# A change to a kernel

A Trainium2 kernel in raw Bass. Each change is traced through the code before it is run; then its result is given, and at the end why.

## The inputs

From the reference program:

~~~python
D_MODEL = 1024
BATCH = 1
SEQ = 256
DEPTH = 2
HEAD_DIM = 64
ROPE_DIM = HEAD_DIM // 4
ROPE_THETA = 500000.0
Q_BLOCK = 128
FOX_HEADS = D_MODEL // (2 * HEAD_DIM)
NSA_HEADS = D_MODEL // (2 * HEAD_DIM)
NSA_KV_GROUPS = 2
NSA_HPG = NSA_HEADS // NSA_KV_GROUPS
CMP_BLOCK = 32
CMP_STRIDE = 16
CMP_HIDDEN = 2 * HEAD_DIM
SLC_BLOCK = 64
SLC_TOPK = 16
WINDOW = 512
DIFF_HEADS = D_MODEL // (2 * HEAD_DIM)
MEM_TOKENS = 256
MEM_HEADS = 4
D_FF = 256 * math.ceil(8 * D_MODEL / 3 / 256)
N_EVEN = (DEPTH + 1) // 2
N_ODD = DEPTH // 2
RMS_EPS = 1e-6
FOX_W = FOX_HEADS * HEAD_DIM
NSA_W = NSA_HEADS * HEAD_DIM
NSA_KV_W = NSA_KV_GROUPS * HEAD_DIM
EVEN_SPLITS = (FOX_W, FOX_W, FOX_W, FOX_HEADS, NSA_W) + (NSA_KV_W,) * 6 + (3 * NSA_HEADS,)
EVEN_IN = sum(EVEN_SPLITS)
MIX_W = FOX_W + NSA_W
DIFF_QK_W = DIFF_HEADS * 2 * HEAD_DIM
DIFF_V_W = DIFF_HEADS * 2 * HEAD_DIM
ODD_IN = 2 * DIFF_QK_W + DIFF_V_W
MEM_W = MEM_HEADS * HEAD_DIM
GRID_W = 64
EPS = 1e-6
NA_HEADS = 8
def setup_inputs(seed=0):
    out = dict(first_inputs(seed))
    for name, value in second_inputs(seed + 1).items():
        if name != "x":
            out[name + "_2"] = value
    return out
def setup_inputs(seed=0):
    import zlib
    import numpy as np
    out = dict(_drawn_inputs(seed))
    spreads = {}
    factors = {'ev_cmp_pos_k': 8.0,
     'ev_cmp_pos_v': 3.152,
     'od_subln_g': 4.622,
     'ffn1_norm_2': 4.678,
     'na_q_norm_2': 8.0,
     'na_k_norm_2': 8.0,
     'na_rpb_2': 26.411,
     'gla_gf_bias_2': 55.808,
     'gla_gb_bias_2': 57.512,
     'gla_out_norm_2': 7.679,
     'mla_cq_norm_2': 8.0,
     'mla_ckv_norm_2': 6.295,
     'mla_q_norm_2': 8.0,
     'mla_k_norm_2': 8.0,
     'ffn2_norm_2': 4.799,
     'gla_gf_up_2': 8.0,
     'gla_gb_up_2': 8.0}
    for name, (base, spread) in spreads.items():
        noise = np.random.default_rng([zlib.crc32(name.encode()), seed]).standard_normal(out[name].shape)
        drawn = base * np.exp(spread * noise) if base else spread * noise
        out[name] = __import__('jax').numpy.asarray(drawn.astype(out[name].dtype))
    for name, factor in factors.items():
        out[name] = (out[name] * factor).astype(out[name].dtype)
    return out
~~~

## The kernel

This version passes the check below. Parts that the changes do not touch are left out, as marked.

~~~python
import itertools
import math
from collections import namedtuple
from contextlib import ExitStack
import numpy as np
import concourse.bass as bass
from concourse import mybir
F32 = mybir.dt.float32
F32R = mybir.dt.float32r
BF16 = mybir.dt.bfloat16
I32 = mybir.dt.int32
ALU = mybir.AluOpType
ACT = mybir.ActivationFunctionType
AX = mybir.AxisListType
P = 128
T = 256
TT = T // P
D = 1024
KD = D // P
# ... lines 20 to 28 left out
NC = (T - CMP_BLOCK) // CMP_STRIDE + 1
D_FF = 2816
# ... lines 31 to 43 left out
GRID_W = 64
NA_H = 8
# ... lines 46 to 68 left out
TBL_W = TBL_HI - TBL_LO
SLOT = 2048
RAW_SLOTS = 6
# ... lines 72 to 77 stand in the diff
    p = np.arange(P)
    t = np.arange(T)
    parts = {}
# ... lines 81 to 102 left out
    half = MLA_ROPE // 2
# ... lines 104 to 115 left out
        arrays.append(np.concatenate(cols, axis=1))
# ... lines 117 to 152 left out
    def up(self, k=1):
        self.n += k
        return self.sem, k
    def now(self):
        return self.sem, self.n
Marks = namedtuple("Marks", "pe act dve pool")
Norm = namedtuple("Norm", "turn split rest")
class Bank:
# ... lines 161 to 164 left out
        self.drained = start
# ... lines 166 to 169 left out
    def drained(self, mark):
# ... lines 171 to 185 left out
class Unit:
    def __init__(self, shape, parts, split=True):
        self.shape, self.parts, self.split = shape, parts, split
        self.used = self.landed = None
        self.whole = self.own = False
# ... lines 191 to 196 stand in the diff
    units = []
    nk = W.shape[0] // P
    for c, n in chunks:
# ... lines 200 to 202 left out
        for k0 in range(0, nk, kk):
# ... lines 204 to 206 left out
def memory_units(wk, wv):
    units = []
    for k0 in range(0, KD, KD // 2):
        src = [w[k0 * P:(k0 + KD // 2) * P, :].rearrange("(k p) n -> p k n", p=P) for w in (wk, wv)]
        units.append(Unit((KD // 2, 2 * MEM_H * HD), lambda v, src=src: [
            (v[:, :, 0:MEM_H * HD], src[0]), (v[:, :, MEM_H * HD:2 * MEM_H * HD], src[1])]))
# ... lines 213 to 234 stand in the diff
            later = memory_units(a["ca_wk"][1], a["ca_wv"][1])
            units += memory_units(a["ca_wk"][0], a["ca_wv"][0]) + later[0:1]
            for m in "kv":
# ... lines 238 to 241 left out
        else:
            units += gemm_units(a["od_w_in"][0], DIFF_CHUNKS)
            units += half_units(a["od_w_out"][0], 0) + half_units(a["od_w_out"][0], KD // 2)
        units += gemm_units(a["ca_wq"][l], chunked(MEM_H * HD))
# ... lines 246 to 256 stand in the diff
        units += gates[1][:half] + gemm_units(a["mla_w_uq_2"][l], MLA_CHUNKS) + gates[1][half:]
# ... lines 258 to 265 stand in the diff
        place = {"next": -(-nc.sbuf_base // 32) * 32}
        def sb(name, shape, dt=F32, over=None):
            size = -(-int(np.prod(shape[1:])) * (2 if dt is BF16 else 4) // 32) * 32
# ... lines 269 to 279 left out
        h_hi = sb("h_hi", [P, KD, T], F32R)
        h_lo = sb("h_lo", [P, KD, T], F32R)
        hT2 = sb("hT2", [P, KD, T])
        o_buf = sb("o_buf", [P, TT, D])
        early = sb("early", [P, a["early"].shape[1]], over=("o_buf", 0))
        sq = sb("sq", [P, TT, D])
        z = sb("z", [P, TT, ZC["gates"]])
        FF_N = 2 * TT * FF_CHUNK
        ff_hid = sb("ff_hid", [P, 2, TT, FF_CHUNK], over=("z", 0))
        ff_silu = sb("ff_silu", [P, 2, TT, FF_CHUNK], over=("z", FF_N))
# ... lines 290 to 292 left out
        qT = sb("qT", [P, KD, T])
        kT = sb("kT", [P, KD, T])
        cq_hi = sb("cq_hi", [P, 2, T], F32R, over=("z", 768))
        cq_lo = sb("cq_lo", [P, 2, T], F32R, over=("z", ZC["gates"] + 768))
        y_hi = sb("y_hi", [P, KD // 2, T], F32R, over=("hT2", 0))
# ... lines 298 to 303 stand in the diff
        gain = sb("gain", [P, TT, D])
        oT_hi = sb("oT_hi", [P, KD // 2, T], F32R, over=("o_buf", D))
        oT_lo = sb("oT_lo", [P, KD // 2, T], F32R)
# ... lines 307 to 314 left out
        up = sb("up", [GLA_RANK + 1, 2, T])
# ... lines 316 to 327 left out
        pe_did = signal("pe_did")
        act_did = signal("act_did")
        dve_did = signal("dve_did")
# ... lines 331 to 334 left out
        more_landed = signal("more_landed")
        late_landed = signal("late_landed")
        gain_landed = [signal(f"gain_landed{i}") for i in range(4)]
# ... lines 338 to 344 stand in the diff
            u.slot, u.before = n % HI_SLOTS, rounds[n - HI_SLOTS] if n >= HI_SLOTS else None
        banks = [Bank(ctx.enter_context(nc.psum_tensor(f"bank{i}", [P, 512], F32)), dve_did.now()) for i in range(8)]
        turn = {"evac": 0, "gain": 0, "taken": 0, "loaded": 0, "parted": 0,
                "normed": [pool_did.now()] * TT, "under way": iter(()), "gentle": False, "steps": 0, "lag": LAG}
        own_units = [u for u in units if u.own]
        block = ctx.enter_context(nc.Block())
        def C(name, shape=None, rows_=P):
# ... lines 352 to 354 left out
        ident = C("ident")
# ... lines 356 to 363 left out
        def fill(n=1):
            while n > 0 and fillers:
                if next(fillers[0], None) is None:
                    fillers.pop(0)
                    continue
                n -= 1
                turn["steps"] += 1
# ... lines 371 to 385 stand in the diff
            u.asked = turn["steps"]
        def part(i, pieces=1):
            u = split_units[i]
            n = u.shape[0] * u.shape[1]
            hi = own_hi[:, 0:n] if u.own else w_hi[:, u.slot, 0:n]
            u.hi = hi.rearrange("p (a b) -> p a b", a=u.shape[0])
            raw_, lo_ = (v.rearrange("p a b -> p (a b)") for v in (u.raw, u.lo))
            def low(cs, rounded):
# ... lines 394 to 399 stand in the diff
                u.pieces.append((cs.stop, u.parted))
            behind = None
            for p0 in range(0, n, n // pieces):
                cs = slice(p0, p0 + n // pieces)
                @block.scalar
                def _(act):
                    act.wait_ge(*u.landed)
# ... lines 407 to 411 left out
                    elif u.before is not None:
                        act.wait_ge(*u.before.used)
                    act.copy(hi[:, cs], raw_[:, cs]).then_inc(*act_did.up())
# ... lines 415 to 423 left out
        def load_first(n):
            for _ in range(n):
# ... lines 426 to 436 stand in the diff
                return True
            if u.before.used is None:
# ... lines 439 to 445 left out
                turn["loaded"] += 1
        def prepare_steps(pieces=1):
# ... lines 448 to 454 stand in the diff
                    pass
        def trickle(n=1):
# ... lines 457 to 460 left out
        def take(ahead=True, pieces=1):
# ... lines 462 to 474 left out
        def to_T(nblk, src, dst, width=P, scale=None, group=2, dst_lo=None, ready=None, fills=0, after=None,
                 times=None):
# ... lines 477 to 481 left out
        def to_T_steps(groups, nblk, src, dst, width=P, scale=None, group=2, dst_lo=None, ready=None, after=None,
                       times=None):
            before = marks() if after is None else after
            for b0 in range(0, nblk, group):
# ... lines 486 to 525 left out
                def _(act):
# ... lines 527 to 533 left out
                    elif scale is None:
                        act.copy(dst(b0, n), ps).then_inc(*act_did.up())
# ... lines 536 to 545 left out
                def _(dve):
                    dve.wait_ge(*act_did.now())
                    if scale is None:
                        dve.tensor_tensor(dst_lo(b0, n), ps, dst(b0, n).bitcast(F32),
                                          ALU.subtract).then_inc(*dve_did.up())
                    else:
                        for b in range(n):
                            dve.scalar_tensor_tensor(dst_lo(b0 + b, 1), ps[:, b:b + 1, :], scale(b0 + b),
                                                     dst(b0 + b, 1).bitcast(F32), ALU.mult,
                                                     ALU.subtract).then_inc(*dve_did.up())
# ... lines 556 to 562 left out
        def unit_steps(h, k0, u, nk, c, n, pair, there, evac, at=None):
# ... lines 564 to 566 left out
        def tile_steps(tt, h, k0, u, nk, c, n, pair, there, evac, at=None):
# ... lines 568 to 571 left out
            for ka in range(0, kk, step):
                last = ka + step == kk
                @block.tensor
                def _(pe):
                    if there is not None and (ka == 0 or there(k0 + ka + step) is not there(k0 + ka)):
                        turned = there(k0 + ka + step)
# ... lines 578 to 601 left out
        def gemm_steps(h, nk, chunks, evac, ready, by_block=False):
            if isinstance(ready, Marks):
                ready = Ready([ready], nk)
            for c, n in chunks:
                pair = [next_bank() for _ in range(TT)]
# ... lines 607 to 634 left out
        def gemm_by_tile(h, nk, chunks, evac, ready):
            whole = []
            for at, (c, n) in enumerate(chunks):
                pair = banks[4 + 2 * at:6 + 2 * at]
# ... lines 639 to 646 left out
        def gemm(h, nk, chunks, evac, ready=None):
# ... lines 648 to 685 left out
            def _(dve):
                if squared is not None:
                    dve.wait_ge(*squared)
                dve.wait_ge(*dve_did.now())
                dve.tensor_scalar(dst, dst, scale, eps, ALU.mult, ALU.add).then_inc(*dve_did.up())
            @block.gpsimd
            def _(pool):
                pool.wait_ge(*dve_did.now())
                pool.tensor_tensor(dst, dst, C("minus_half")[:, 0:n], ALU.pow).then_inc(*pool_did.up())
# ... lines 695 to 731 left out
        def scale_heads(dst, src, r, heads):
            w = src.shape[3]
            def part(eng, tt):
                return eng.tensor_tensor(dst[:, tt], src[:, tt],
                                         r[:, tt * heads:(tt + 1) * heads].unsqueeze(2).broadcast_to([P, heads, w]),
                                         ALU.mult)
# ... lines 738 to 755 left out
        def attention(groups, pT, after=None, plan=None):
# ... lines 757 to 766 left out
            def scores(i):
# ... lines 768 to 772 left out
                def _(pe):
# ... lines 774 to 784 left out
                    for tt in range(TT):
                        pairs = [g["qk"](j, tt) for j in range(2)]
                        for m in range(len(pairs[0])):
                            for j in range(2):
                                l, r = pairs[j][m]
                                mm = pe.matmul(tile(i, j, tt), l, r, start=(m == 0 and (tt == 0 or not masked)),
# ... lines 791 to 795 left out
                    if masked:
                        for j in range(2):
                            w = g["mask"].shape[2]
                            mm = pe.matmul(diagonal(i, j) if w == P else view(i, j)[:, :, 0:w], bf_ident[:, :], g["mask"],
# ... lines 800 to 872 left out
            def normed(i):
# ... lines 874 to 876 left out
                sums, recip = js[:, 8:12], js[:, 12:16]
# ... lines 878 to 900 left out
            def turned(i):
# ... lines 902 to 904 left out
                for j in range(2):
                    bank = next_bank()
                    @block.tensor
                    def _(pe):
                        pe.wait_ge(*bank.drained)
                        pe.wait_ge(*s["normed"][j])
# ... lines 911 to 916 left out
            def copied(i):
# ... lines 918 to 920 left out
                def _(act):
                    act.wait_ge(*s["turned"][0])
                    act.copy(pT[0:kw, 0, 0:w], s["tbanks"][0].t[0:kw, 0:w]).then_inc(*act_did.up())
                s["tbanks"][0].drained = act_did.now()
                @block.vector
                def _(dve):
                    dve.wait_ge(*s["turned"][1])
                    dve.tensor_copy(pT[0:kw, 1, 0:w], s["tbanks"][1].t[0:kw, 0:w]).then_inc(*dve_did.up())
                s["tbanks"][1].drained = dve_did.now()
            def summed(i):
                g, s = groups[i], st[i]
                kw = g["kw"]
                first = g.get("first", True)
# ... lines 934 to 970 left out
                if g["by"] == "rows":
                    @block.scalar
                    def _(act):
                        act.wait_ge(*full)
                        act.copy(g["out"], bank.t[:, 0:TT * P].rearrange("p (t w) -> p t w", t=TT)).then_inc(*act_did.up())
                    bank.drained = act_did.now()
                    return
                hi, lo = g["out"]
                w = T if g["by"] == "halves" else 2 * T
                @block.scalar
                def _(act):
                    act.wait_ge(*full)
                    act.copy(hi, bank.t[:, 0:w]).then_inc(*act_did.up())
                @block.vector
                def _(dve):
                    dve.wait_ge(*act_did.now())
                    dve.tensor_tensor(lo, bank.t[:, 0:w], hi.bitcast(F32), ALU.subtract).then_inc(*dve_did.up())
# ... lines 988 to 991 left out
            def begin(i):
# ... lines 993 to 1024 left out
        def ffn(ready, r, finish, following=None):
            before = marks()
            NF = D_FF // FF_CHUNK
# ... lines 1028 to 1033 stand in the diff
                def _(pe):
                    if k0 == 0:
                        for tt in tiles:
                            pe.wait_ge(*pair[c % 2][tt].drained)
                    pe.wait_ge(*u.parted)
# ... lines 1039 to 1050 left out
            def hidden(c, tiles=range(TT)):
                full = pe_did.now()
                for tt in tiles:
                    bank = pair[c % 2][tt]
                    @block.scalar
                    def _(act):
                        act.wait_ge(*full)
                        if c >= 2:
                            act.wait_ge(*hid_done[(c - 2, tt)])
                        elif c == 0:
                            act.wait_ge(*before.dve)
                            act.wait_ge(*turn["normed"][tt])
# ... lines 1063 to 1065 left out
                    def _(dve):
                        dve.wait_ge(*act_did.now())
                        dve.wait_ge(*turn["normed"][tt])
                        if c >= 2:
                            dve.wait_ge(*turned[c - 2])
# ... lines 1071 to 1078 stand in the diff
                    for b in range(KB):
                        for tt in range(TT):
                            m = pe.transpose(bank.t[:, (b * TT + tt) * P:(b * TT + tt + 1) * P],
                                             ff_hid[:, c % 2, tt, b * P:(b + 1) * P], ident)
                    m.then_inc(*pe_did.up())
# ... lines 1084 to 1086 left out
                def _(act):
                    act.wait_ge(*turned[c])
                    if c >= 2:
                        act.wait_ge(*down_done[c - 2])
                    act.copy(ff_hi[:, c % 2, :, :], ps).then_inc(*act_did.up())
                @block.vector
                def _(dve):
                    dve.wait_ge(*act_did.now())
                    dve.tensor_tensor(ff_lo[:, c % 2, :, :], ps, ff_hi[:, c % 2, :, :].bitcast(F32),
                                      ALU.subtract).then_inc(*dve_did.up())
                split[c] = bank.drained = dve_did.now()
            def down(c, u, blocks=range(KB)):
                @block.tensor
                def _(pe):
# ... lines 1101 to 1103 left out
                    pe.wait_ge(*split[c])
                    pe.wait_ge(*u.parted)
                    for b in blocks:
                        for tt in range(TT):
                            ts_ = slice(tt * P, (tt + 1) * P)
                            for half in range(2):
                                m = three_products(pe, acc[tt * 2 + half].t[:, :], ff_hi[:, c % 2, b, ts_],
                                                   ff_lo[:, c % 2, b, ts_], u, b, slice(half * 512, (half + 1) * 512),
                                                   c == 0 and b == 0, c == NF - 1 and b == KB - 1)
                    m.then_inc(*pe_did.up())
# ... lines 1114 to 1119 stand in the diff
                def _(pe):
                    pe.wait_ge(*split[NF - 1])
                    pe.wait_ge(*u.parted)
# ... lines 1123 to 1130 left out
            first = [take(ahead=False), take(ahead=False)]
            for tt in range(TT):
                gate_up(0, first[0], 0, [tt])
                if tt == 0:
                    ready.later(banks[4:8])
# ... lines 1136 to 1156 stand in the diff
                    for done in [last_down(u, tt, half) for half in range(2)]:
                        finish(*done)
                return None
# ... lines 1160 to 1180 left out
        def add_half(tt, c, n, bank, full):
            @block.vector
            def _(dve):
                dve.wait_ge(*full)
                dve.wait_ge(*squares_read["x"])
                xs = x[:, tt, c:c + n]
                dve.scalar_tensor_tensor(xs, bank.t[:, :], 0.5, xs, ALU.mult, ALU.add).then_inc(*dve_did.up())
# ... lines 1188 to 1190 left out
        def begin_norm(src, col, r):
# ... lines 1192 to 1208 left out
            def split_half(tt, half, full, at_):
                ts_ = slice(tt * P, (tt + 1) * P)
                for q in (2 * half, 2 * half + 1):
# ... lines 1212 to 1220 left out
                    def _(dve):
                        dve.wait_ge(*act_did.now())
                        for b in range(2):
                            dve.scalar_tensor_tensor(h_lo[:, k0 + b, ts_], bank.t[:, b * P:(b + 1) * P], gains[b],
                                                     h_hi[:, k0 + b, ts_].bitcast(F32), ALU.mult,
                                                     ALU.subtract).then_inc(*dve_did.up())
# ... lines 1227 to 1238 left out
            first = {}
            def turn_first():
                first["full"], first["at"] = turn_tile(0, banks[0:4])
# ... lines 1242 to 1271 left out
        def load_gain(src):
# ... lines 1273 to 1275 left out
            def _(sp):
                sp.wait_ge(*gain_used[g])
                sp.dma_start(gain[:, g, :], src.partition_broadcast(P)).then_inc(*gain_landed[g].up(16))
# ... lines 1279 to 1281 left out
        class Sublayer:
# ... lines 1283 to 1285 left out
            def leave(self, tt, c, n, bank, full):
# ... lines 1287 to 1304 left out
                def end():
# ... lines 1306 to 1309 left out
            def summed(self, tt):
                @block.vector
                def _(dve):
                    dve.wait_ge(*self.squared)
                    dve.scalar_tensor_tensor(stat[:, 60 + tt:61 + tt], stat[:, 56 + tt:57 + tt], EPS,
                                             stat[:, 58 + tt:59 + tt], ALU.add, ALU.add).then_inc(*dve_did.up())
                @block.gpsimd
                def _(pool):
                    pool.wait_ge(*dve_did.now())
                    pool.tensor_tensor(stat[:, 60 + tt:61 + tt], stat[:, 60 + tt:61 + tt], C("minus_half")[:, 0:1],
                                       ALU.pow).then_inc(*pool_did.up())
                self.powered[tt] = pool_did.now()
            def multiply(self, tt, c, bank, squared):
                gv, landed, _ = self.gain
# ... lines 1324 to 1344 left out
        def blocks_of(hi, lo, n, first=0):
# ... lines 1346 to 1358 left out
        def _(sp):
            sp.dma_start(x[:, 0, :], a["x"][0, 0:P, :]).then_inc(*const_landed.up(16))
        landed = const_landed.now()
        load_first(1)
        @block.sync
        def _(sp):
            sp.dma_start(x[:, 1, :], a["x"][0, P:T, :]).then_inc(*second_landed.up(16))
# ... lines 1366 to 1368 left out
        def _(sp):
            sp.dma_start(const[:, FIRST:CONST_N], a["const"][:, FIRST:CONST_N]).then_inc(*more_landed.up(16))
        load_first(2)
        @block.sync
        def _(sp):
            sp.dma_start(early[:, :], a["early"]).then_inc(*late_landed.up(16))
            for at_, m in ((0, "k"), (HD, "k"), (2 * HD, "v")):
                sp.dma_start(w2_kv[:, at_:at_ + HD], a[f"ev_cmp_w2_{m}"][0]).then_inc(*late_landed.up(16))
            sp.dma_start(gate[:, :, :], a["mem"][0].rearrange("(t p) d -> p t d", p=P)).then_inc(*late_landed.up(16))
# ... lines 1378 to 1389 left out
        def _(dve):
            dve.wait_ge(*landed)
        @block.gpsimd
        def _(pool):
            pool.memset(rs[:, :], 1.0).then_inc(*pool_did.up())
        @block.scalar
        def _(act):
            act.wait_ge(*pool_did.now())
            act.activation(small[:, 0:1], rs[:, 31:32], ACT.Copy, scale=1.0).then_inc(*act_did.up())
            act.wait_ge(*landed)
        @block.gpsimd
        def _(pool):
            pool.wait_ge(*landed)
        bank = next_bank()
        @block.tensor
        def _(pe):
            pe.wait_ge(*landed)
            for tile in range(2):
                m = pe.transpose(bank.t[:, tile * P:(tile + 1) * P], rows[:, tile, :], ident)
            m.then_inc(*pe_did.up())
        full = pe_did.now()
# ... lines 1411 to 1419 left out
        bank.drained = dve_did.now()
        @block.scalar
        def _(act):
            act.wait_ge(*bank.drained)
        def rotate(v, heads, half, cos, sin, work=sq, before=None):
            x1, x2 = v[:, :, :, 0:half], v[:, :, :, half:2 * half]
            shape = [P, TT, heads, half]
# ... lines 1427 to 1470 left out
        def _(dve):
            dve.tensor_copy(bf_ident[:, :], ident).then_inc(*dve_did.up())
# ... lines 1473 to 1483 left out
            def _(dve):
                dve.wait_ge(*more_landed.now())
                dve.tensor_copy(bf_causal[:, :], causal[:, 0:P]).then_inc(*dve_did.up())
                dve.tensor_copy(bf_short[:, 0:TT * NC], C("cmp")).then_inc(*dve_did.up())
# ... lines 1488 to 1494 left out
        hi = float(np.float32(6.28125))
# ... lines 1496 to 1552 left out
        def memory_multiply(l, k0, at):
# ... lines 1554 to 1557 left out
            def keep(tt, c, n, bank, full):
                r = rs[:, 28 + tt:29 + tt]
                @block.scalar
                def _(act):
                    act.wait_ge(*full)
                    act.wait_ge(*mem_marks["normed"])
                    act.activation(memory_kv[l][:, tt, :], bank.t[:, 0:n], ACT.Copy, scale=r).then_inc(*act_did.up())
                bank.drained = act_did.now()
# ... lines 1566 to 1577 left out
        def out_steps(acc, h, k0, ready, leave=None):
# ... lines 1579 to 1586 left out
        def half_of_o(k0, after, scale=None):
# ... lines 1588 to 1592 left out
        def even_mixer(post_gain):
# ... lines 1594 to 1610 left out
                def _(dve):
                    dve.wait_ge(*logged)
                    for m in range(3):
                        dve.tensor_copy(lf3[:, :, 32 * m:32 * m + FOX_H], lfs).then_inc(*dve_did.up())
# ... lines 1615 to 1696 left out
            def compress():
# ... lines 1698 to 1707 left out
                for m, name in enumerate(("kc", "vc")):
                    for g in range(2):
                        bank = next_bank()
                        @block.tensor
                        def _(pe):
# ... lines 1713 to 1719 left out
                            for tt in range(TT):
                                src = z[:, tt, EV[name] + g * HD:EV[name] + (g + 1) * HD]
                                mm = pe.matmul(bank.t[HD:P, 0:T], src, C("shift", (TT,))[:, tt, :],
# ... lines 1723 to 1725 left out
                        def _(dve):
                            dve.wait_ge(*pe_did.now())
                            dve.tensor_copy(wins[m][:, g, :], bank.t[:, 0:T]).then_inc(*dve_did.up())
# ... lines 1729 to 1732 left out
                for m in range(2):
# ... lines 1734 to 1736 left out
                    def _(pe):
# ... lines 1738 to 1741 left out
                        for l in range(NL):
                            mm = pe.matmul(bank.t[:, 0:3 * NC].rearrange("p (g c) -> p g c", g=3), cw1.raw[:, l, :],
# ... lines 1744 to 1749 left out
                    def _(dve):
                        dve.wait_ge(*before.pool)
                        dve.wait_ge(*pe_did.now())
                        dve.tensor_copy(pos_h, bank.t[:, 2 * NC:2 * NC + 1]).then_inc(*dve_did.up())
# ... lines 1754 to 1760 left out
                    def _(act):
                        act.wait_ge(*positioned)
                        act.activation(hidden, bank.t[:, 0:2 * NC], ACT.Gelu_apprx_tanh,
                                       bias=sq[:, 0, 64 + m:65 + m]).then_inc(*act_did.up())
# ... lines 1765 to 1944 left out
                def _(dve):
                    dve.wait_ge(*squared)
                    for tt in range(TT):
                        dve.tensor_reduce(r[:, tt * HH:(tt + 1) * HH], v[:, tt], AX.X, ALU.add).then_inc(*dve_did.up())
# ... lines 1949 to 1976 left out
            first_half = out_steps(acc, h_in, 0, there["half"])
# ... lines 1978 to 2028 left out
                    def _(dve):
                        dve.wait_ge(*pe_did.now())
                        dve.tensor_scalar(qT[:, 0:PAIRS, ts_], ps, HD ** -0.5, None, ALU.mult).then_inc(*dve_did.up())
# ... lines 2032 to 2034 left out
                    def _(act):
                        act.wait_ge(*pe_did.now())
                        act.activation(qT[:, 0:PAIRS, ts_], ps, ACT.Copy, scale=HD ** -0.5).then_inc(*act_did.up())
# ... lines 2038 to 2102 left out
                    def _(act):
                        act.wait_ge(*full)
                        act.copy(pT_of(tt, j), bank.t[:, :]).then_inc(*act_did.up())
# ... lines 2106 to 2108 left out
                def _(dve):
                    dve.wait_ge(*full)
                    dve.tensor_copy(pT_of(tt, j), bank.t[:, :]).then_inc(*dve_did.up())
# ... lines 2112 to 2129 left out
                def _(act):
                    act.wait_ge(*pe_did.now())
                    act.copy(h_hi[:, 0:PAIRS, ts_], ps).then_inc(*act_did.up())
                @block.vector
                def _(dve):
                    dve.wait_ge(*act_did.now())
                    dve.tensor_tensor(h_lo[:, 0:PAIRS, ts_], ps, h_hi[:, 0:PAIRS, ts_].bitcast(F32),
                                      ALU.subtract).then_inc(*dve_did.up())
# ... lines 2138 to 2253 left out
            def _(pool):
                pool.wait_ge(*got)
                for tt in range(TT):
                    pool.tensor_tensor(bias_h[s][:, tt, :], bias_h[s][:, tt, :], C("na"), ALU.add).then_inc(
                        *pool_did.up())
# ... lines 2259 to 2261 left out
            def _(act):
                act.wait_ge(*after.pe)
                act.wait_ge(*after.act)
                act.wait_ge(*after.dve)
                act.activation(dst, src, ACT.Silu).then_inc(*act_did.up())
        gate_there, gate_used, mixed, last = {}, {}, {}, {}
        def start_gates(before, chunks=chunked(D)):
# ... lines 2269 to 2292 left out
                def _(pool):
                    pool.wait_ge(*dve_did.now())
                    pool.wait_ge(*mixed[(tt, c)])
                    pool.tensor_tensor(sum_, sum_, mine, ALU.add).then_inc(*pool_did.up())
# ... lines 2297 to 2462 left out
            def _(act):
                act.wait_ge(*pe_did.now())
                act.wait_ge(*before.dve)
                act.activation(dec, bank.t[:, 0:16], ACT.Exp).then_inc(*act_did.up())
# ... lines 2467 to 2965 left out
~~~

## The check

Each version is built for the chip and then run in the instruction-level simulator with its race detector on. The run must end, and the outputs must be finite and agree with the reference within bounds. A version can fail by a data race, a semaphore race, a deadlock, NaN or inf, wrong values, a read of memory that it has not written, or a refusal by the build. The simulator fills memory that was never written with NaN and refuses most reads of bytes that still belong to an earlier tile.

## Change 1, to the kernel above

~~~diff
--- before.py
+++ after.py
@@ -72,6 +72,7 @@
 HI_SLOTS = 3
 LAG = 1
 FF_CHUNK = 256
+FAST_PAIRS = (4, 8)
 PIECES = 4
 GLA_FILLS = (4, 8, 12, 4)
 def constants():
@@ -191,6 +192,10 @@
         self.opened = self.before = None
         self.at = self.asked = 0
         self.pieces = []
+        self.slot_before = self.place = None
+        self.pieces_n = 1
+        self.last_sum = None
+        self.summed = True
     def parted_upto(self, k):
         return next(mark for end, mark in self.pieces if end >= k * self.shape[1])
 def gemm_units(W, chunks):
@@ -213,22 +218,51 @@
     return units
 def half_units(W, k0):
     return gemm_units(W[k0 * P:(k0 + KD // 2) * P, :], chunked(D))
+Seven = namedtuple("Seven", "b11 b12 b21 b22 t1 t2 t3 t4")
 def ffn_units(wg, wu, wd):
-    units = []
     chunks = wd.shape[0] // FF_CHUNK
-    for c in range(chunks + 1):
-        if c < chunks:
-            for k0 in range(0, KD, KD // 2):
-                src = [w[k0 * P:(k0 + KD // 2) * P, c * FF_CHUNK:(c + 1) * FF_CHUNK].rearrange(
-                    "(k p) n -> p k n", p=P) for w in (wg, wu)]
-                units.append(Unit((KD // 2, 2 * FF_CHUNK), lambda v, src=src: [
-                    (v[:, :, 0:FF_CHUNK], src[0]), (v[:, :, FF_CHUNK:2 * FF_CHUNK], src[1])]))
-        if c >= 1:
-            src = wd[(c - 1) * FF_CHUNK:c * FF_CHUNK, :].rearrange("(k p) n -> p k n", p=P)
-            units.append(Unit((FF_CHUNK // P, D), lambda v, src=src: [(v, src)]))
-    return units
+    def gate_up(c, k0):
+        src = [w[k0 * P:(k0 + KD // 2) * P, c * FF_CHUNK:(c + 1) * FF_CHUNK].rearrange(
+            "(k p) n -> p k n", p=P) for w in (wg, wu)]
+        return Unit((KD // 2, 2 * FF_CHUNK), lambda v: [
+            (v[:, :, 0:FF_CHUNK], src[0]), (v[:, :, FF_CHUNK:2 * FF_CHUNK], src[1])])
+    def down(c):
+        src = wd[c * FF_CHUNK:(c + 1) * FF_CHUNK, :].rearrange("(k p) n -> p k n", p=P)
+        return Unit((FF_CHUNK // P, D), lambda v: [(v, src)])
+    loads, takes, sevens, owed, c = [], [], {}, [], 0
+    while c < chunks:
+        if c in FAST_PAIRS:
+            b11, b21, b12, b22 = [gate_up(c + m, k0) for m in range(2) for k0 in (0, KD // 2)]
+            t1, t2, t3, t4 = [Unit(b11.shape, None) for _ in range(4)]
+            for u in (b11, b21, b22, t1, t2, t3, t4):
+                u.summed, u.pieces_n = False, 2
+            sevens[c] = Seven(b11, b12, b21, b22, t1, t2, t3, t4)
+            before = down(c - 1)
+            loads += [b11, b12, b22, b21, before]
+            takes += [b11, t1, t2, b21, before, t3, t4, b22]
+            owed = [c, c + 1]
+            c += 2
+            continue
+        both = [gate_up(c, 0), gate_up(c, KD // 2)]
+        both += [down(m) for m in owed]
+        loads += both
+        takes += both
+        owed = [] if c + 1 in FAST_PAIRS else [c]
+        c += 1
+    both = [down(m) for m in owed]
+    return loads + both, takes + both, sevens
 def weight_stream(a):
-    units = []
+    loads, takes, sevens, units = [], [], [], []
+    def flush():
+        loads.extend(units)
+        takes.extend(units)
+        units.clear()
+    def feed_forward(*w):
+        flush()
+        first, second, third = ffn_units(*w)
+        loads.extend(first)
+        takes.extend(second)
+        sevens.append(third)
     for l in range(DEPTH):
         if l % 2 == 0:
             units += gemm_units(a["ev_w_in"][0], FOX_CHUNKS + NSA_CHUNKS)
@@ -246,11 +280,11 @@
         units[-1].own = True
         src = a["ca_wo"][l].rearrange("(k p) n -> p k n", p=P)
         units.append(Unit((MEM_H * HD // P, D), lambda v, src=src: [(v, src)]))
-        units += ffn_units(a["ffn_wg"][l], a["ffn_wu"][l], a["ffn_wd"][l])
+        feed_forward(a["ffn_wg"][l], a["ffn_wu"][l], a["ffn_wd"][l])
     for l in range(DEPTH):
         w_in = a["w_in_2"][l]
         gates = [gemm_units(w_in, [(ZC["gates"] + i * D + c, n) for c, n in chunked(D)]) for i in range(3)]
-        units += ffn_units(a["ffn1_w1_2"][l], a["ffn1_w3_2"][l], a["ffn1_w2_2"][l])
+        feed_forward(a["ffn1_w1_2"][l], a["ffn1_w3_2"][l], a["ffn1_w2_2"][l])
         units += gemm_units(w_in, IN_CHUNKS)
         units += gates[0] + gemm_units(a["w_br_na_2"][l], chunked(D))
         half = len(gates[1]) // 2
@@ -258,8 +292,8 @@
         units += gemm_units(a["mla_w_ukv_2"][l], chunked(MLA_H * (MLA_NOPE + MLA_V)))
         units += gemm_units(a["w_br_gla_2"][l], chunked(D)) + gates[2] + gemm_units(a["w_br_mla_2"][l], chunked(D))
         units += half_units(a["w_out_2"][l], 0) + half_units(a["w_out_2"][l], KD // 2)
-        units += ffn_units(a["ffn2_w1_2"][l], a["ffn2_w3_2"][l], a["ffn2_w2_2"][l])
-    return units
+        feed_forward(a["ffn2_w1_2"][l], a["ffn2_w3_2"][l], a["ffn2_w2_2"][l])
+    return loads, takes, sevens
 def program(nc, a, const_where, col_of, out):
     ctx = ExitStack()
     with ctx:
@@ -298,6 +332,14 @@
         y_lo = sb("y_lo", [P, KD // 2, T], F32R, over=("hT2", KD // 2 * T))
         own_hi = sb("own_hi", [P, SLOT], F32R, over=("hT2", 0))
         tmp = sb("tmp", [P, TT, D])
+        hn = sb("hn", [P, KD, T], over=("tmp", 0))
+        extra = [sb(f"extra_{name}", [P, SLOT], over=(name, 0)) for name in ("hT2", "o_buf", "tmp")]
+        extra_lo = [sb(f"extra_lo_{name}", [P, SLOT], F32R, over=(name, 0)) for name in ("hT2", "o_buf", "tmp")]
+        mixed_hi = sb("mixed_hi", [P, 7, KD // 2, P], F32R, over=("qT", 0))
+        mixed_raw = sb("mixed_raw", [P, 4, KD // 2, P], over=("z", 4 * FF_N))
+        mixed_lo = sb("mixed_lo", [P, 6, KD // 2, P], F32R, over=("z", 4 * FF_N))
+        mixed_last = sb("mixed_last", [P, KD // 2, P], F32R, over=("kT", KD * T - KD // 2 * P))
+        parts_of = sb("parts_of", [P, 4, 2 * FF_CHUNK], over=("sq", 0))
         raw = sb("raw", [P, RAW_SLOTS, SLOT])
         w_lo = sb("w_lo", [P, RAW_SLOTS, SLOT], F32R, over=("raw", 0))
         w_hi = sb("w_hi", [P, HI_SLOTS, SLOT], F32R)
@@ -338,7 +380,9 @@
         slot_landed = [signal(f"slot_landed{i}") for i in range(RAW_SLOTS)]
         out_landed = signal("out_landed")
         misc_landed = signal("misc_landed")
-        units = weight_stream(a)
+        loads, units, sevens = weight_stream(a)
+        for n, u in enumerate(loads):
+            u.place, u.slot_before = n % RAW_SLOTS, loads[n - RAW_SLOTS] if n >= RAW_SLOTS else None
         split_units = [u for u in units if u.split]
         rounds = [u for u in split_units if not u.own]
         for n, u in enumerate(rounds):
@@ -371,15 +415,15 @@
                 if turn["gentle"]:
                     trickle()
         def load(i):
-            u = units[i]
+            u = loads[i]
             n = u.shape[0] * u.shape[1]
-            slot = i % RAW_SLOTS
+            slot = u.place
             u.raw = raw[:, slot, 0:n].rearrange("p (a b) -> p a b", a=u.shape[0])
             u.lo = w_lo[:, slot, 0:n].rearrange("p (a b) -> p a b", a=u.shape[0])
             @block.sync
             def _(sp):
-                if i >= RAW_SLOTS:
-                    sp.wait_ge(*units[i - RAW_SLOTS].used)
+                if u.slot_before is not None:
+                    sp.wait_ge(*u.slot_before.used)
                 for dst, src in u.parts(u.raw):
                     sp.dma_start(dst, src).then_inc(*slot_landed[slot].up(16))
             u.landed = slot_landed[slot].now()
@@ -394,6 +438,8 @@
                 @block.vector
                 def _(dve):
                     dve.wait_ge(*rounded)
+                    if u.last_sum is not None:
+                        dve.wait_ge(*u.last_sum)
                     dve.tensor_tensor(lo_[:, cs], raw_[:, cs], hi[:, cs].bitcast(F32), ALU.subtract).then_inc(
                         *dve_did.up())
                 u.parted = dve_did.now()
@@ -426,11 +472,13 @@
                 load(turn["loaded"])
                 turn["loaded"] += 1
         def slot_free(n):
-            return n < len(units) and (n < RAW_SLOTS or units[n - RAW_SLOTS].used is not None)
+            return n < len(loads) and (loads[n].slot_before is None or loads[n].slot_before.used is not None)
         def may_part(n):
             if n >= len(split_units) or split_units[n].landed is None:
                 return False
             u = split_units[n]
+            if not u.summed:
+                return False
             if u.own:
                 return u.opened is not None
             if u.before is None:
@@ -448,7 +496,7 @@
             load_more()
             while may_part(turn["parted"]):
                 turn["parted"] += 1
-                yield from part(turn["parted"] - 1, pieces)
+                yield from part(turn["parted"] - 1, max(pieces, split_units[turn["parted"] - 1].pieces_n))
         def prepare(pieces=1):
             for steps in (turn["under way"], prepare_steps(pieces)):
                 for _ in steps:
@@ -1028,6 +1076,7 @@
             KB = FF_CHUNK // P
             pair = [banks[0:2], banks[2:4]]
             acc = banks[4:8]
+            seven = sevens.pop(0)
             hid_done, turned, split, down_done = {}, {}, {}, {}
             def gate_up(c, u, k0, tiles=range(TT)):
                 @block.tensor
@@ -1071,8 +1120,8 @@
                         dve.scalar_tensor_tensor(ff_hid[:, c % 2, tt, :], bank.t[:, FF_CHUNK:2 * FF_CHUNK], r(tt),
                                                  ff_silu[:, c % 2, tt, :], ALU.mult, ALU.mult).then_inc(*dve_did.up())
                     hid_done[(c, tt)] = bank.drained = dve_did.now()
-            def transposes(c):
-                bank = pair[c % 2][0]
+            def transposes(c, bank=None):
+                bank = bank or pair[c % 2][0]
                 @block.tensor
                 def _(pe):
                     pe.wait_ge(*hid_done[(c, 1)])
@@ -1114,6 +1163,179 @@
                 down_done[c] = pe_did.now()
                 if blocks[-1] == KB - 1:
                     u.used = down_done[c]
+            mixing = {}
+            def token_scales():
+                bank = banks[7]
+                @block.tensor
+                def _(pe):
+                    pe.wait_ge(*bank.drained)
+                    for tt in range(TT):
+                        pe.wait_ge(*turn["normed"][tt])
+                        m = pe.matmul(bank.t[:, tt * P:(tt + 1) * P], r(tt).broadcast_to([P, P]), ident,
+                                      start=True, stop=True)
+                    m.then_inc(*pe_did.up())
+                spread = pe_did.now()
+                @block.vector
+                def _(dve):
+                    dve.wait_ge(*before.pe)
+                    dve.wait_ge(*before.act)
+                    dve.wait_ge(*before.pool)
+                    dve.tensor_tensor(hn[:, :, :], h_hi[:, :, :].bitcast(F32), h_lo[:, :, :].bitcast(F32),
+                                      ALU.add).then_inc(*dve_did.up())
+                    dve.wait_ge(*spread)
+                    dve.wait_ge(*dve_did.now())
+                    dve.tensor_tensor(hn[:, :, :], hn[:, :, :],
+                                      bank.t[:, 0:T].unsqueeze(1).broadcast_to([P, KD, T]),
+                                      ALU.mult).then_inc(*dve_did.up())
+                bank.drained = mixing["scaled"] = dve_did.now()
+            def quarter(tt, half):
+                return hn[:, half * (KD // 2):(half + 1) * (KD // 2), tt * P:(tt + 1) * P]
+            def mix_tokens():
+                s1, s2, s3, s4 = (mixed_raw[:, m, :, :] for m in range(4))
+                @block.vector
+                def _(dve):
+                    dve.wait_ge(*mixing["scaled"])
+                    dve.tensor_tensor(s1, quarter(1, 0), quarter(1, 1), ALU.add).then_inc(*dve_did.up())
+                    dve.tensor_tensor(s3, quarter(0, 0), quarter(1, 0), ALU.subtract).then_inc(*dve_did.up())
+                    dve.wait_ge(*dve_did.now())
+                    dve.tensor_tensor(s2, s1, quarter(0, 0), ALU.subtract).then_inc(*dve_did.up())
+                    dve.wait_ge(*dve_did.now())
+                    dve.tensor_tensor(s4, quarter(0, 1), s2, ALU.subtract).then_inc(*dve_did.up())
+                sums = dve_did.now()
+                @block.scalar
+                def _(act):
+                    act.wait_ge(*before.pe)
+                    act.wait_ge(*before.dve)
+                    act.wait_ge(*before.pool)
+                    act.wait_ge(*mixing["scaled"])
+                    act.copy(mixed_hi[:, 4:6, :, :].rearrange("p a b n -> p (a b) n"),
+                             hn[:, :, 0:P]).then_inc(*act_did.up())
+                    act.copy(mixed_hi[:, 6, :, :], quarter(1, 1)).then_inc(*act_did.up())
+                    act.wait_ge(*sums)
+                    act.copy(mixed_hi[:, 0:4, :, :], mixed_raw[:, :, :, :]).then_inc(*act_did.up())
+                mixing["rounded"] = act_did.now()
+            def split_tokens():
+                @block.vector
+                def _(dve):
+                    dve.wait_ge(*mixing["rounded"])
+                    dve.tensor_tensor(mixed_lo[:, 4:6, :, :].rearrange("p a b n -> p (a b) n"), hn[:, :, 0:P],
+                                      mixed_hi[:, 4:6, :, :].rearrange("p a b n -> p (a b) n").bitcast(F32),
+                                      ALU.subtract).then_inc(*dve_did.up())
+                    dve.tensor_tensor(mixed_last[:, :, :], quarter(1, 1), mixed_hi[:, 6, :, :].bitcast(F32),
+                                      ALU.subtract).then_inc(*dve_did.up())
+                    dve.tensor_tensor(mixed_lo[:, 0:4, :, :], mixed_raw[:, :, :, :],
+                                      mixed_hi[:, 0:4, :, :].bitcast(F32), ALU.subtract).then_inc(*dve_did.up())
+                mixing["split"] = dve_did.now()
+            def place_sums(g):
+                for u, m in ((g.t1, 0), (g.t2, 1), (g.t4, 2)):
+                    u.raw, u.lo = (v[:, :].rearrange("p (a b) -> p a b", a=u.shape[0]) for v in (extra[m], extra_lo[m]))
+                g.t3.raw, g.t3.lo = g.b12.raw, g.b12.lo
+            def weight_sum(u, one, other, op, *landed):
+                @block.vector
+                def _(dve):
+                    for mark in landed:
+                        dve.wait_ge(*mark)
+                    dve.tensor_tensor(u.raw, one.raw, other.raw, op).then_inc(*dve_did.up())
+                u.landed = dve_did.now()
+            def first_sum(g):
+                place_sums(g)
+                weight_sum(g.t1, g.b12, g.b11, ALU.subtract, g.b12.landed, g.b11.landed,
+                           mixing["split"], mixing.get("multiplied", before.pe))
+                g.t1.summed = True
+            def middle_sums(g):
+                weight_sum(g.t3, g.b22, g.b12, ALU.subtract, g.b22.landed)
+                weight_sum(g.t2, g.t3, g.b11, ALU.add, g.t3.landed)
+                for u in (g.b11, g.b22, g.t3):
+                    u.summed, u.last_sum = True, dve_did.now()
+                g.t1.last_sum = dve_did.now()
+            def last_sum(g):
+                weight_sum(g.t4, g.b21, g.t2, ALU.subtract, g.b21.landed, g.t2.landed)
+                for u in (g.b21, g.t2, g.t4):
+                    u.summed, u.last_sum = True, dve_did.now()
+            MIXED = {"s1": 0, "s2": 1, "s3": 2, "s4": 3, "a11": 4, "a12": 5, "a22": 6}
+            def product(name, u, bank, waits, first=True):
+                m = MIXED[name]
+                lo = mixed_last[:, :, :] if m == 6 else mixed_lo[:, m, :, :]
+                @block.tensor
+                def _(pe):
+                    pe.wait_ge(*mixing["split"])
+                    for mark in waits:
+                        pe.wait_ge(*mark)
+                    pe.wait_ge(*u.parted)
+                    for k in range(KD // 2):
+                        hi, low = mixed_hi[:, m, k, :], lo[:, k, :]
+                        begin, end = first and k == 0, k == KD // 2 - 1
+                        pe.matmul(bank.t[:, :], hi, u.hi[:, k, :], start=begin, stop=False, skip_group_check=True)
+                        pe.matmul(bank.t[:, :], hi, u.lo[:, k, :], start=False, stop=False, skip_group_check=True)
+                        mm = pe.matmul(bank.t[:, :], low, u.hi[:, k, :], start=False, stop=end, skip_group_check=True)
+                    mm.then_inc(*pe_did.up())
+                u.used = pe_did.now()
+            def keep(m, bank):
+                @block.scalar
+                def _(act):
+                    act.wait_ge(*pe_did.now())
+                    act.wait_ge(*before.dve)
+                    if mixing.get("taken", {}).get(m) is not None:
+                        act.wait_ge(*mixing["taken"][m])
+                    act.copy(parts_of[:, m, :], bank.t[:, :]).then_inc(*act_did.up())
+                return act_did.now()
+            def joined(c, tt, m, into, kept, bank, full):
+                out_, part_ = parts_of[:, into, :], parts_of[:, m, :]
+                @block.vector
+                def _(dve):
+                    dve.wait_ge(*kept)
+                    dve.wait_ge(*full)
+                    dve.tensor_tensor(out_, part_, bank.t[:, :], ALU.add).then_inc(*dve_did.up())
+                sums = dve_did.now()
+                @block.scalar
+                def _(act):
+                    act.wait_ge(*sums)
+                    act.wait_ge(*hid_done[(c - 2, tt)])
+                    act.activation(ff_silu[:, c % 2, tt, :], out_[:, 0:FF_CHUNK], ACT.Silu).then_inc(*act_did.up())
+                active = act_did.now()
+                def multiply():
+                    @block.vector
+                    def _(dve):
+                        dve.wait_ge(*active)
+                        dve.wait_ge(*turned[c - 2])
+                        dve.tensor_tensor(ff_hid[:, c % 2, tt, :], out_[:, FF_CHUNK:2 * FF_CHUNK],
+                                          ff_silu[:, c % 2, tt, :], ALU.mult).then_inc(*dve_did.up())
+                    hid_done[(c, tt)] = dve_did.now()
+                    mixing.setdefault("taken", {})[into] = dve_did.now()
+                return sums, multiply
+            def fast_pair(c, g):
+                (a_, f_), (e_, d_) = pair[c % 2], pair[(c + 1) % 2]
+                take()
+                product("a11", g.b11, a_, [a_.drained])
+                s1 = keep(0, a_)
+                take()
+                product("s1", g.t1, d_, [d_.drained])
+                fifth = pe_did.now()
+                transposes(c - 1)
+                take()
+                product("s2", g.t2, a_, [s1], False)
+                s16 = keep(1, a_)
+                take()
+                product("a12", g.b21, f_, [f_.drained])
+                f_.drained, multiply = joined(c, 0, 0, 0, s1, f_, pe_did.now())
+                down(c - 1, take())
+                multiply()
+                take()
+                product("s3", g.t3, a_, [s16], False)
+                g.b12.used = g.t3.used
+                s167 = keep(2, a_)
+                a_.drained = s167
+                fifth_read, multiply = joined(c + 1, 1, 2, 3, s167, d_, fifth)
+                take()
+                product("a22", g.t4, e_, [e_.drained])
+                multiply()
+                e_.drained, multiply = joined(c, 1, 2, 2, s167, e_, pe_did.now())
+                take()
+                product("s4", g.b22, d_, [fifth_read], False)
+                multiply()
+                d_.drained, multiply = joined(c + 1, 0, 1, 1, s16, d_, pe_did.now())
+                multiply()
+                mixing["multiplied"] = pe_did.now()
             def last_down(u, tt, half):
                 bank, ts_ = acc[tt * 2 + half], slice(tt * P, (tt + 1) * P)
                 @block.tensor
@@ -1136,21 +1358,41 @@
                     prepare()
                 gate_up(0, first[1], KD // 2, [tt])
                 hidden(0, [tt])
-            for c in range(1, NF + 1):
-                if c < NF:
-                    gate_up(c, take(), 0)
-                if 1 <= c < NF:
+            c = 1
+            while c < NF:
+                if c in FAST_PAIRS:
+                    fast_pair(c, seven[c])
+                    c += 2
+                    continue
+                follows = c - 2 in FAST_PAIRS
+                g = seven.get(c + 1)
+                gate_up(c, take(), 0)
+                if c == 1:
+                    token_scales()
+                if g is not None:
+                    first_sum(g)
+                transposes(c - 2 if follows else c - 1, pair[(c + 1) % 2][1] if follows else None)
+                if c == 2:
+                    mix_tokens()
+                if g is not None:
+                    middle_sums(g)
+                gate_up(c, take(), KD // 2)
+                if g is not None:
+                    last_sum(g)
+                hidden(c)
+                if c == 2:
+                    split_tokens()
+                if follows:
                     transposes(c - 1)
-                if c < NF:
-                    gate_up(c, take(), KD // 2)
-                    hidden(c)
+                    down(c - 2, take())
                 if c == NF - 1:
                     u = take()
                     down(c - 1, u, range(KB // 2))
                     transposes(c)
                     down(c - 1, u, range(KB // 2, KB))
-                elif c < NF:
+                else:
                     down(c - 1, take())
+                c += 1
             if following is None:
                 u = take(pieces=PIECES)
                 for tt in range(TT):
~~~

### Trace

1. The hunks in order:
- Constants and `Unit`: adds `FAST_PAIRS = (4, 8)` and fields `slot_before`, `place`, `pieces_n`, `last_sum`, `summed`.
- `ffn_units`/`weight_stream`: load order and take order now differ, and there is a `Seven` per pair.
- SBUF: `hn` and `extra[2]` over `tmp`; `extra` over `hT2`, `o_buf`; `mixed_hi` over `qT`; `mixed_raw`/`mixed_lo` over `z`; `mixed_last` over `kT`; `parts_of` over `sq`.
- `load`, `slot_free`, `may_part`, `part`: slots come from `loads`, parting is gated by `summed`, and the low split waits for `last_sum`.
- `transposes`: takes an optional bank.
- `ffn`: `token_scales` on banks[7], `mix_tokens`, `split_tokens`, weight sums, `product`, `keep`, `joined`, `fast_pair`, and a new main loop.

2. Is the algebra right? The four `gate_up` units are b11=(c,k0=0), b21=(c,4), b12=(c+1,0), b22=(c+1,4). Sums: t1=b12-b11, t3=b22-b12, t2=t3+b11, t4=b21-t2. Tokens: s1=a21+a22, s2=s1-a11, s3=a11-a21, s4=a12-s2. Results:
- (c,0) = a11·b11 + a12·b21.
- (c+1,1) = a11·b11+s2·t2+s3·t3 plus s1·t1.
- (c,1) = the same three plus a22·t4, whose sign is already turned.
- (c+1,0) = a11·b11+s2·t2 plus s1·t1+s4·b22.

This is Winograd's form, and it is correct.

3. Do the overlays fit? `mixed_hi` holds 7·4·128=3584 floats. `qT` holds 2048, so 1536 run into `kT`, and `mixed_last` begins at 2048-512=1536. They touch without overlap if `kT` directly follows `qT`, as the two consecutive `sb` calls suggest. `mixed_lo[:,4:6]` starts at float 2048, just past `mixed_raw`. `parts_of` is 2048 floats, all of `sq`. The size of `z` is not printed in numbers.

4. Does `token_scales` read finished data? The last `h_lo` writes precede `gate_up(0, first[1], 4, [1])`. `hidden(0,[1])` then makes ACT wait for `full`, and DVE wait for ACT, so the later DVE read of both h halves is ordered. The matmul gives out[m,n]=r[n], as needed. Its second `start=True` clears bits only, and nothing accumulates on the first columns. banks[7] gets a fresh `drained` mark before `down(0)`; that function's acc wait is in left-out lines.

5. Do takes match the loop? c=3: gate halves, down 2. Pair 4: b11,t1,t2,b21,down 3,t3,t4,b22, as `fast_pair` takes them. c=6: two halves, down 4, down 5; the loop consumes exactly that. c=7: halves, down 6. Pair 8 repeats. c=10: halves, down 8, down 9, then down 10. The counts agree.

6. Are the raw units landed before the sums? With gu3_0 at load n, b11, b12, b22 are n+3..n+5, whose slots were held by gu2_0, gu2_1 and down 1, all used before c=3. b21 at n+6 needs gu3_0, used before the second take. `last_sum` follows that take. At c=7 the old holders are gu6_1, down 4, down 5 and gu7_0, which works likewise.

7. In-place splits destroy raw, since `w_lo` is over `raw`. b11, b22 and t3 wait for the `middle_sums` mark, and b21, t2 and t4 for the last one. `t3.raw = b12.raw` is written after t1 read b12. `g.b12.used = g.t3.used` protects the slot.

8. `parts_of` reuse: `keep` waits for `taken[m]`, set after the multiply of that entry. Entry 3 is written by DVE after a wait for `s167`, whose `keep` waited for a DVE mark later than entry 3's last multiply, and that multiply had waited for the ACT read. This is ordered.

9. Banks inside pair 4: a_=bank0, f_=bank1, e_=bank2, d_=bank3. Accumulation in bank0 waits s1, then s16. Bank3 takes s1·t1, DVE reads it (`fifth_read`), and s4·b22 adds after that mark. `transposes(3)` uses bank2, and `a22` waits its drain. These accesses are ordered and the accumulation bits survive.

10. Next, what follows the pair. The DVE order at its end is:
- E: sum of (4,1), reading bank2.
- `multiply()` giving `hid_done[(4,1)]`.
- D: sum of (5,0), `joined(c + 1, 0, 1, 1, s16, d_, ...)`, reading bank3.
- `multiply()` giving `hid_done[(5,0)]`.

At c=6 comes `transposes(4, pair[7 % 2][1])`, which is bank3. The printed body has one wait, `pe.wait_ge(*hid_done[(c, 1)])`, followed directly by the `for b` loop. There is no wait on `bank.drained`. `hid_done[(4,1)]` is lower than D's mark, so it does not cover D's read of bank3.

11. Could another PE wait cover D? Between s4·b22 and those transposes stands `gate_up(6, take(), 0)`. It waits `pair[0][tt].drained`: bank0 by `s167`, bank1 by the (4,0) sum, both before D. It also waits gu6_0's `parted`. In the three-slot ring gu6_0's predecessor is t3 (order t3,t4,b22,gu6_0), whose `used` is set before the take of t4. Its raw slot was down 2's, long free. `prepare_steps` parts while `may_part` holds, so the takes of t4 or b22 can part it before D is issued. The body of `take` and part of `may_part` are left out, so this rests on lookahead, which `ahead=True` indicates. Then no edge runs from D to the PE write: a read and a write of one PSUM bank without order. By the Trainium skill's PSUM page, a TensorE write against a VectorE access of one bank and quadrant is a collision.

12. A second place: `transposes(5)` reads `ff_hid[:, 1, 0]` and `ff_hid[:, 1, 1]` and waits only `hid_done[(5,1)]`. In ordinary chunks tile 1 is finished last, but in the pair (5,1) is multiplied before t4's take and (5,0) very last. The intervening PE wait is gu6_1's `parted`; its ring predecessor t4 is used before the take of b22, so that mark too may precede the (5,0) multiply. `hidden(6)` places no wait on PE. The SBUF read is then unordered with its writer. Pair 8 repeats both at c=10.

13. Does `hidden(6)` itself suffer? It waits `turned[4]`, already set, and its banks 0 and 1 are gated by `gate_up`. Nothing is wrong there.

14. Weighing: the algebra, streams and overlays hold as far as printed. The first fault expected is bank3 at c=6, where `transposes` relies on a mark older than D; the ff_hid read follows. In time D would likely finish during gate_up's many matmuls, so values could come out right, but an ordering detector would object. The doubt lies in the unseen `take`: parting gu6_0 only after D would close the first. The forecast is a data race.

Verdict before the run: it fails with a data race (chance of passing: 35 in 100).

### Result

The version failed with a data race.

~~~text
PsumBankConflict: PSUM bank conflict (core 0): PE WRITE(bank3) and the earlier DVE READ(bank3) both use PSUM bank 3, partitions 0-31, and nothing orders them: the earlier instruction is DVE instruction #506 and engine PE is only synchronized with DVE instructions through #505.
Prior Instruction I-5967 : DVE TensorTensor wait:S[pe_did]>=201 out=[dt.float32@parts_of_82_set+512:[[2048, 128], [1, 512]]] in=[dt.float32@parts_of_82_set+512:[[2048, 128], [1, 512]], dt.float32@bank3_set:[[512, 128], [1, 512]]] op=AluOpType.add  update:S[dve_did]++1
Current Instruction I-6033 :  PE Matmult wait:S[dve_did]>=505 out=[dt.float32@bank3_set:[[512, 128], [1, 128]]] in=[dt.float32@const_49_set:[[1593, 128], [1, 128]], dt.float32@ff_hid_58_set:[[1024, 128], [1, 128]]] start_tensor_calc=True stop_tensor_calc=True is_transpose=True tile_size=(128, 128) tile_position=(0, 0) 
~~~

## Trying a fix

Step 10 found it: DVE #506 is D, reading bank3 into `parts_of` offset 512; the PE write waits 505, `hid_done[(4,1)]`. A repair can make `transposes` await `bank.drained`, and `hid_done[(c, 0)]` for step 12's same slip. Inside `transposes`, both waits serve every pair.

~~~diff
--- before.py
+++ after.py
@@ -1125,4 +1125,6 @@
                 @block.tensor
                 def _(pe):
+                    pe.wait_ge(*bank.drained)
+                    pe.wait_ge(*hid_done[(c, 0)])
                     pe.wait_ge(*hid_done[(c, 1)])
                     for b in range(KB):
~~~

At c=6 `bank.drained` of bank3 is D's mark, so the transposes follow its read; `hid_done[(5,0)]` then orders the last multiply before `transposes(5)`. Pair 8 is covered too. Every awaited DVE instruction is issued earlier and depends only on earlier PE work, so a deadlock is unlikely. The remaining risk is what the first fault hid: the overlays on `sq`, `tmp`, `hT2` and `o_buf` against later sublayers, partly in left-out lines, and accuracy. Chance of passing: 70 in 100.

The patched version passed the check.

The pass confirms both waits together; neither was tested alone, and the patched version was not run on a chip. It cures the fault. For an ordinary chunk on its default bank, `bank.drained` names a DVE mark no later than `hid_done[(c, 1)]`, so that wait adds nothing there. In `transposes(5)` and `transposes(9)` the mark of the default bank is later than `hid_done[(c, 1)]`, since the (c - 1, 1) sum reads that bank after the (c, 1) multiply, but the transposes of chunk c - 1 already waited for a later DVE mark. The patch orders only what the data and the bank require, and gives up no part of the change.

## Why change 1 failed

The deciding rule, from the message and the Trainium skill's PSUM page, is that two engines on one bank and quadrant need an order. In the passing kernel the bank was always `pair[c % 2][0]`. Its last reader was the tile 0 multiply, queued on DVE ahead of the tile 1 multiply that `hid_done[(c, 1)]` marks. The missing wait is real on a chip, though the matmuls of `gate_up` may usually hide it (not run).

The trace in hindsight. Steps 10 and 11 decided it. Step 11 leaned on the left-out parts of `take` and `may_part`; the message settles that doubt, since it shows that no other wait of PE covered the read.

Step 12 is false in "(5,1) is multiplied before t4's take": the join's add precedes that take, but `multiply()` follows `take()` and `product("a22", g.t4, ...)`, and precedes b22's take. Its finding survives: `hid_done[(5, 1)]` does not cover the later (5,0) multiply. The failing run stopped before that place, and whether gu6_1's `parted` covers it rests on left-out lines. The patched version waits for `hid_done[(c, 0)]` there, so it does not have that fault.

To carry over. When a change sends a helper to a different PSUM bank or reorders the tiles that feed it, compare the marks that order the helper with the last access to that bank by another engine and the last writer of every tile it reads.
